# A change to a kernel

A Trainium2 kernel in raw Bass. Each change is traced through the code before it is run; then its result is given, and at the end why.

## The inputs

From the reference program:

~~~python
D_MODEL = 1024
BATCH = 1
SEQ = 512
DEPTH = 2
DEC_BATCH = 8
DEC_SEQ = 4
PAST_LEN = 4096
PAGE_SIZE = 128
N_MIXERS = 2
N_GLA = (DEPTH + 1) // 2
N_HGRN = DEPTH // 2
CHUNK = 64
GLA_HEADS = 4
GLA_KEY_DIM = D_MODEL // 2
GLA_VAL_DIM = D_MODEL
GLA_DK = GLA_KEY_DIM // GLA_HEADS
GLA_DV = GLA_VAL_DIM // GLA_HEADS
GLA_GATE_RANK = 16
GLA_GATE_NORM = 16.0
HGRN_EXPAND = 128
HGRN_HEADS = D_MODEL // HGRN_EXPAND
HGRN_F_DIM = D_MODEL
HGRN_I_DIM = D_MODEL
HGRN_DF = HGRN_F_DIM // HGRN_HEADS
HGRN_DI = HGRN_I_DIM // HGRN_HEADS
D_FF = 2816
PLE_DIM = 256
RMS_EPS = 1e-6
kernel_name = 'hybrid_gla_hgrn2_macaron_step'
_drawn_inputs = setup_inputs
def setup_inputs(seed: int = 0) -> dict:
    key = jax.random.key(seed)
    ks = iter(jax.random.split(key, 40))
    nrm = lambda shape, scale: jax.random.normal(next(ks), shape, jnp.float32) * scale
    gain = lambda shape: 1.0 + nrm(shape, 0.02)
    D = D_MODEL
    gla_in_w = 2 * GLA_KEY_DIM + 2 * GLA_VAL_DIM + GLA_GATE_RANK
    hgrn_in_w = 2 * HGRN_F_DIM + 2 * HGRN_I_DIM
    return {
        'x_prompt': nrm((BATCH, SEQ, D), 1.0),
        'x_sample': nrm((DEC_BATCH, DEC_SEQ, D), 1.0),
        'state_gla': nrm((N_GLA, DEC_BATCH, GLA_HEADS, GLA_DK, GLA_DV), 0.5),
        'state_hgrn': nrm((N_HGRN, DEC_BATCH, HGRN_HEADS, HGRN_DF, HGRN_DI), 0.5),
        'p_prompt': nrm((DEPTH, BATCH, SEQ, PLE_DIM), 1.0),
        'p_sample': nrm((DEPTH, DEC_BATCH, DEC_SEQ, PLE_DIM), 1.0),
        'ffn1_norm': gain((DEPTH, D)),
        'ffn1_w_gu': nrm((DEPTH, D, 2 * D_FF), D ** -0.5),
        'ffn1_w_down': nrm((DEPTH, D_FF, D), D_FF ** -0.5),
        'mix_norm': gain((DEPTH, D)),
        'gla_w_in': nrm((N_GLA, D, gla_in_w), D ** -0.5),
        'gla_w_gk_up': nrm((N_GLA, GLA_GATE_RANK, GLA_KEY_DIM), GLA_GATE_RANK ** -0.5),
        'gla_b_gk': nrm((N_GLA, GLA_KEY_DIM), 0.1),
        'gla_gn': gain((N_GLA, GLA_DV)),
        'gla_w_out': nrm((N_GLA, GLA_VAL_DIM, D), GLA_VAL_DIM ** -0.5),
        'hgrn_w_in': nrm((N_HGRN, D, hgrn_in_w), D ** -0.5),
        'hgrn_gn': gain((N_HGRN, HGRN_DI)),
        'hgrn_w_out': nrm((N_HGRN, HGRN_I_DIM, D), HGRN_I_DIM ** -0.5),
        'hgrn_lower_bounds': nrm((DEPTH, HGRN_F_DIM), 0.1),
        'ffn2_norm': gain((DEPTH, D)),
        'ffn2_w_gu': nrm((DEPTH, D, 2 * D_FF), D ** -0.5),
        'ffn2_w_down': nrm((DEPTH, D_FF, D), D_FF ** -0.5),
        'ple_norm': gain((DEPTH, D)),
        'ple_w_gate': nrm((DEPTH, D, D), D ** -0.5),
        'ple_w_proj': nrm((DEPTH, PLE_DIM, D), PLE_DIM ** -0.5),
        'final_norm': gain((D,)),
    }
def setup_inputs(seed=0):
    import zlib
    import numpy as np
    out = dict(_drawn_inputs(seed))
    spreads = {}
    factors = {'ffn1_norm': 3.729,
     'gla_gn': 15.034,
     'hgrn_gn': 57.296,
     'ffn2_norm': 6.566,
     'ple_norm': 64.0,
     'final_norm': 7.773}
    for name, (base, spread) in spreads.items():
        noise = np.random.default_rng([zlib.crc32(name.encode()), seed]).standard_normal(out[name].shape)
        drawn = base * np.exp(spread * noise) if base else spread * noise
        out[name] = __import__('jax').numpy.asarray(drawn.astype(out[name].dtype))
    for name, factor in factors.items():
        out[name] = (out[name] * factor).astype(out[name].dtype)
    return out
~~~

## The kernel

This version passes the check below. Parts that the changes do not touch are left out, as marked.

~~~python
from contextlib import ExitStack
import concourse.bass as bass
from concourse import mybir
ALU = mybir.AluOpType
ACT = mybir.ActivationFunctionType
F32 = mybir.dt.float32
F32R = mybir.dt.float32r
U32 = mybir.dt.uint32
P = 128
D = 1024
KT_D = D // P
T_PROMPT = 512
N_SEQ, T_SEQ = 8, 4
T_SAMPLE = N_SEQ * T_SEQ
T = T_PROMPT + T_SAMPLE
HALF = T // 2
# ... lines 17 to 41 left out
LASTTILE = T - P
# ... lines 43 to 79 left out
        self.feat0 = [0, 9, 17, 29][gi]
# ... lines 81 to 85 left out
        self.norm = 1 if self.gla else 5
# ... lines 87 to 107 left out
def build(nc, a, o):
    with ExitStack() as ctx:
        _build(nc, a, o, ctx)
def _build(nc, a, o, ctx):
    def sb(name, shape, dt=F32, where=ctx):
        return where.enter_context(nc.sbuf_tensor(name, shape, dt))
    ps = ctx.enter_context(nc.psum_tensor("ps", [P, 8, 512], F32))
    psf = ps[:].rearrange("p b n -> p (b n)")
    H = sb("h_resid", [P, KT_D, T])
    UH = sb("u_high", [P, KT_D, T], F32R)
    UL = sb("u_low", [P, KT_D, T], F32R)
    RAW = sb("w_raw", [P, RING, UNIT])
# ... lines 120 to 125 stand in the diff
    seqmask = sb("seqmask", [P, 2, REP])
    SEL = sb("sample_rows", [P, 2, T_SAMPLE])
    vecs = sb("vectors", [P, VROWS])
    lbd = sb("lbd", [P, 6, KT_D])
    consts = sb("consts", [P, 2])
# ... lines 131 to 136 stand in the diff
    DECS = sb("decay_seq", [P, 4, N_SEQ])
    with ExitStack() as region:
        HH = sb("hid_high", [P, NF, T], F32R, region)
        HL = sb("hid_low", [P, NF, T], F32R, region)
    with ExitStack() as region:
        sb("al6_free", [P, NF * T - 4 * 512 - 8 * KH * HALF], F32, region)
        SUM = sb("w_sums", [P, 4, 512], F32, region)
        TD = sb("u_diffs", [P, 4, 2, KH * HALF], F32R, region)
        HID = sb("hidden", [P, NF, T], F32, region)
    with ExitStack() as region:
        sb("al7_free", [P, NF * T - 8 * KH * HALF], F32, region)
        TDF = sb("u_diffs_full", [P, 4, 2, KH * HALF], F32, region)
    with ExitStack() as region:
        sb("al8_free", [P, 2 * NF * T - 5 * D], F32, region)
        XIN = sb("x_tok", [P, 5, D], F32, region)
    with ExitStack() as region:
        YF = sb("y_feat", [P, KT_D, T], F32, region)
        YT = sb("y_tok", [P, 5, D], F32, region)
    with ExitStack() as region:
# ... lines 156 to 161 left out
    with ExitStack() as region:
        OHB = sb("o_high_b", [P, 4, T], F32R, region)
    with ExitStack() as region:
# ... lines 165 to 175 left out
    with ExitStack() as region:
        for nm, w in (("al_q", 4 * T), ("al_k", 4 * T), ("al_g", 4 * T), ("al_v", 5 * VCOLS), ("al_at", 16 * P),
                      ("al_ats", 4 * T_SAMPLE), ("al_og", KT_D * T)):
            sb(nm, [P, w], F32, region)
# ... lines 180 to 183 left out
    with ExitStack() as region:
        for nm, w in (("al3_q", 4 * T), ("al3_k", 4 * T), ("al3_g", 4 * T), ("al3_v", 5 * VCOLS), ("al3_at", 16 * P),
                      ("al3_ats", 4 * T_SAMPLE)):
            sb(nm, [P, w], F32, region)
        OL = sb("o_low", [P, KT_D, T], F32R, region)
    with ExitStack() as region:
        sb("al2_q", [P, 4 * T], F32, region)
        ORS = sb("head_rstd", [P, 4, T], F32, region)
    with ExitStack() as region:
        for nm, w in (("al4_q", 4 * T), ("al4_k", 4 * T), ("al4_g", 4 * T), ("al4_v", 5 * VCOLS)):
            sb(nm, [P, w], F32, region)
        OHA = sb("o_high_a", [P, 4, T], F32R, region)
    with ExitStack() as region:
        for nm, w in (("al5_q", 4 * T), ("al5_k", 4 * T), ("al5_g", 4 * T), ("al5_v", 5 * VCOLS)):
            sb(nm, [P, w], F32, region)
# ... lines 199 to 202 left out
        return 2 * (e % 4) + e // 4 if e < 8 else 8
    gn = vecs[:, ROW_GN:ROW_GN + 3]
    bgk = vecs[:, ROW_BGK:ROW_BGK + 4]
# ... lines 206 to 212 stand in the diff
        "gd_ln k_made gate_made q_made kt_zero wup_zero k0_made diff_made ek_made eq_made kt_made qt_made lvl_mm lvl_out "
        "diag_mm diag_out sdiag_out slvl_out chunk_exp qin_made ksuf_made ksuf_exp kdec_made dec_made "
        "kd_turned kds_turned vec_turned vec_made kd_out u_mm s_made kmask_made us_mm snew_made o_mm os_mm "
# ... lines 216 to 221 left out
    def pair(b):
        return ps[:, b:b + 2, 0:HALF]
# ... lines 224 to 254 left out
    def sample_of(t, gr, h):
        t0 = gr.NH * T_PROMPT + h * T_SAMPLE
# ... lines 257 to 277 left out
    def p_sample_col(kt):
        return HALF + 32 + kt * T_SAMPLE
    T3, T2, T1, T4 = range(4)
    S3, S1, S2, S4 = range(4)
    P7 = ssq[:, 0:HALF]
# ... lines 283 to 293 left out
        return per * (NK * F + k) + i
    def prod_no(F, k, i):
# ... lines 296 to 302 stand in the diff
    block = ctx.enter_context(nc.Block())
    @block.sync
    def _(sp):
# ... lines 306 to 350 left out
        def store_states(gr):
# ... lines 352 to 354 left out
            sp.dma_start(out_p[0, 0, gr.h0:gr.h0 + gr.NH].rearrange("h k v -> k h v"),
                         ST[:, 3, :].rearrange("p (h v) -> p h v", h=gr.NH)).then_inc(s["out_state"], 16)
            for half in range(2):
                sp.wait_ge(s["snew_made"], N_SEQ * gr.gi + 4 * half + 4)
                for h in range(gr.NH):
                    sp.dma_start(out_s[0, 4 * half:4 * half + 4, gr.h0 + h].rearrange("b k v -> k b v"),
                                 S0[:, 4 * half:4 * half + 4, h * gr.V:(h + 1) * gr.V]).then_inc(s["out_state"], 16)
# ... lines 362 to 386 left out
        def ple(l):
            n = START["ple", l]
            for i, m in enumerate(PLE_ORDER):
# ... lines 390 to 394 left out
                if i == 3:
                    sp.wait_ge(s["h_done"], 8 * (4 * l + 3) + 8)
# ... lines 397 to 411 left out
        sp.wait_ge(s["out_state"], 16 * N_STATE[4])
    @block.tensor
    def _(pe):
# ... lines 415 to 419 left out
        def products(slot, nk, k0, kt_total, bank, xh, xl, m0=0, kw=P, before=None, w0=0, cut=HALF, read=None):
            for k in range(nk):
# ... lines 422 to 424 left out
                for part, (wk, x) in enumerate((("h", xh), ("h", xl), ("l", xh))):
                    for hf, (t0, t1) in enumerate(((0, cut), (cut, T))):
                        mm = pe.matmul(ps[:, bank + hf, 0:t1 - t0], weights(slot, w0 + k, wk, m0, P, kw),
                                       x[:, kk - w0, t0:t1],
# ... lines 429 to 432 left out
        def wait_u(e):
            def before(kk):
                pe.wait_ge(s["u_done"], 8 * e + kk + 1)
            return before
        def vectors():
            pe.wait_ge(s["const_dma"], 16 * (N_VEC_LOADS - 1))
            pe.wait_ge(s["h_done"], 8)
# ... lines 440 to 455 stand in the diff
            down = base + UP_UNITS
            def chunk(f):
                bank = 4 * f
                if f == 0 and e == 0:
                    pe.wait_ge(s["h_done"], 5)
                elif f == 0:
# ... lines 462 to 475 stand in the diff
                    if e == 0 and f == 1 and up == 0:
                        pe.wait_ge(s["vec_made"], 2)
            def block_of(x, kh, th):
                return lambda k: x[:, kh * KH + k, th * HALF:(th + 1) * HALF]
            def diff(t):
                return [lambda k, p=p: TD[:, t, p, k * HALF:(k + 1) * HALF] for p in range(2)]
            def product(h, xh, xl, bank, start):
                for k in range(KH):
                    for part, (w, x) in enumerate(((WH, xh), (WH, xl), (WL, xh))):
                        mm = pe.matmul(ps[:, bank, 0:HALF], half_slot(w, base, h)[:, k * P:(k + 1) * P], x(k),
# ... lines 486 to 523 left out
            def down_tile(i, m4, first):
                if first:
                    pe.wait_ge(s["prod_out"], nth(F, 4, NK - 2 if m4 < 2 else NK - 1, 4))
                else:
                    pe.wait_ge(s["h_done"], 8 * (e + 1) + m4 + 1)
                for u, (k0, k1) in enumerate(DOWN_KT):
# ... lines 530 to 541 left out
        def feature_tile(gr, j, n):
            e = gr.norm
            b = gr.feat_bank(j)
            if j < 2 and gr.g == 0:
# ... lines 546 to 553 stand in the diff
                if gr.g == 1:
                    pe.wait_ge(s["snew_made"], N_SEQ * gr.gi)
                    pe.wait_ge(s["var_ln"], 2 * gr.gi)
                else:
                    pe.wait_ge(s["feat_out"], gr.feat0 + 1)
            elif j == gr.nfeat + 1:
                pe.wait_ge(s["v_out"], 5 * gr.gi + 2)
            elif j == gr.nfeat + 2:
                pe.wait_ge(s["v_out"], 5 * gr.gi + 5)
# ... lines 563 to 568 stand in the diff
            elif gr.g == 1 and j == 1:
                pe.wait_ge(s["var_ln"], 2 * gr.gi - 1)
            unit_ready(n)
# ... lines 572 to 578 stand in the diff
            for j in range(gr.nfeat):
                feature_tile(gr, j, n)
                n += 1
# ... lines 582 to 598 left out
        def values(gr, u, n):
            unit_ready(n)
            for c in range(5):
                t0 = c * P if c < 4 else LASTTILE
                if u == 0 and c == 0:
                    pe.wait_ge(s["feat_out"], gr.feat0 + gr.nfeat + 1)
# ... lines 605 to 616 left out
        def diagonal(gr):
            gi = gr.gi
            pe.wait_ge(s["feat_out"], gr.feat0 + gr.nfeat)
# ... lines 620 to 662 left out
        def gk(gr, heads):
            for h in heads:
                if h == 0:
                    pe.wait_ge(s["w_gkup_in"], 16)
                pe.wait_ge(s["feat_out"], gr.feat0 + (1, 2, 4, 5)[h])
# ... lines 668 to 671 left out
        def mix(gr):
# ... lines 673 to 688 left out
            pe.wait_ge(s["feat_out"], gr.feat0 + gr.nfeat + 2)
# ... lines 690 to 703 left out
            pe.wait_ge(s["feat_out"], gr.feat0 + gr.nfeat + 4)
# ... lines 705 to 764 left out
        def out_proj(l):
# ... lines 766 to 788 left out
            for m in range(2, KT_D):
# ... lines 790 to 792 left out
                else:
                    pe.wait_ge(s["h_done"], 8 * e + {2: 1, 3: 2, 4: 3, 6: 4, 7: 4}[m])
# ... lines 795 to 803 left out
        def ple(l):
            n = START["ple", l]
            e = 4 * l + 3
            for i, m in enumerate(PLE_ORDER):
                unit_ready(n + i)
                if m is not None:
                    if m == 0:
                        pe.wait_ge(s["h_done"], 8 * e + 6)
                    elif 2 <= m < 6:
                        pe.wait_ge(s["p_out"], 8 * l + m + 3)
                    elif m >= 6:
                        pe.wait_ge(s["ple_t"], 8 * l + m - 3)
# ... lines 816 to 822 stand in the diff
                        for c in range(4):
                            turn_chunk(ps[:, 6 + kt, c * P:(c + 1) * P], PIN[:, c, kt * P:(kt + 1) * P], c)
# ... lines 825 to 830 stand in the diff
                            pe.wait_ge(s["p_lo"], 2 * l + 2)
                            pe.wait_ge(s["rstd_done"], e + 1)
# ... lines 833 to 838 left out
        def turn(src, m, bank):
            for c in range(4):
# ... lines 841 to 847 stand in the diff
        pe.wait_ge(s["x_in"], 16)
        for m in range(KT_D):
# ... lines 850 to 856 left out
            if m >= 4:
                pe.wait_ge(s["h_done"], m - 3)
            turn(XIN, m, 2 * (m % 4)).then_inc(s["x_turned"], 1)
# ... lines 860 to 879 left out
        pe.wait_ge(s["ssq_added"], 8 * 8 + 7)
        for i, sums in enumerate((ssq, tU)):
            if i:
                pe.wait_ge(s["sq_done"], 8 * 8 + 8)
            pe.wait_ge(s["ssq_turned"], i + 1)
            for c in range(5):
                cols = P if c < 4 else T_SAMPLE
                t0 = (2 * i + c // 2) * P
# ... lines 888 to 890 left out
        mm.then_inc(s["norm_mm"], 1)
        for c in range(3, 5):
            if c == 3:
                pe.wait_ge(s["ln_done"], N_LN)
# ... lines 895 to 900 left out
    def _(act):
        def high(n):
# ... lines 903 to 910 left out
            act.activation(WH[:, slot, :], RAW[:, slot, :], ACT.Copy).then_inc(s["hi_made"], 1)
        def square_out(e, m):
            act.wait_ge(s["h_done"], 8 * e + m + 1)
            act.wait_ge(s["ssq_added"], 8 * e + m - 1)
            act.activation((tG, tU)[m % 2][:, :], H[:, m, :], ACT.Square).then_inc(s["sq_done"], 1)
        def scaled_out(m):
            act.activation(YF[:, m, :], H[:, m, :], ACT.Copy, scale=gain_of(8, m)).then_inc(s["y_even"], 1)
            act.wait_ge(s["y_even"], m + 1)
            act.activation(odd_chunks(YF[:, m, :]), odd_chunks(H[:, m, :], -1), ACT.Copy, scale=gain_of(8, m))\
               .then_inc(s["y_made"], 1)
        def high_out(e, m):
            act.activation(UH[:, m, :], H[:, m, :], ACT.Copy, scale=gain_of(e, m)).then_inc(s["uh_done"], 1)
        def tile_out(e, m, mc):
            act.wait_ge(s["h_done"], m + (8 * e + 1))
            if not isinstance(m, int) or 8 * e + m >= 2:
                act.wait_ge(s["ssq_added"], m + (8 * e - 1))
            if not isinstance(m, int):
                act.wait_ge(s["pool_const"], 1)
            if e < 8:
                act.activation(flat_of(UH, m), flat_of(H, m), ACT.Copy,
                               scale=gain_of(e, m)).then_inc(s["uh_done"], 1)
            act.activation((tG, tU)[mc % 2][:, :], flat_of(H, m), ACT.Square).then_inc(s["sq_done"], 1)
        def gain_of(e, m):
            return gains[:, gain_row(e), m:m + 1] if isinstance(m, int) else \
# ... lines 935 to 943 stand in the diff
            if by_token:
                act.activation(rstdT[:, :], rstdT[:, :], ACT.Exp, scale=-0.5)
            act.activation(rstd[:, :], rstd[:, :], ACT.Exp, scale=-0.5).then_inc(s["rstd_done"], 1)
        def ffn(F):
# ... lines 948 to 957 left out
            def high_rows(k):
                g = wait_raw(k, 0)
                wait_free(k, "P2", 0)
                act.activation(half_slot(WH, base, 0, 2), RAW[:, g, :], ACT.Copy).then_inc(s["sum_hi"], 1)
            def high_sum2(k):
                wait_free(k, "P6", 2)
                act.wait_ge(s["sums_made"], nth(F, 3, k, 2))
                act.activation(half_slot(WH, base, 4), SUM[:, S2, :], ACT.Copy).then_inc(s["sum_hi"], 1)
            def high_sums(k):
                wait_free(k, "P5", 1)
                act.wait_ge(s["sums_made"], nth(F, 3, k, 1))
                act.activation(half_slot(WH, base, 2, 2), SUM[:, S3:S1 + 1, :].rearrange("p i n -> p (i n)"), ACT.Copy)\
                   .then_inc(s["sum_hi"], 1)
            def high_corner(k):
                u = wait_raw(k, 1)
                wait_free(k, "P4", 3)
                act.activation(half_slot(WH, base, 6), RAW[:, u, 512:1024], ACT.Copy).then_inc(s["sum_hi"], 1)
            def high_sum4(k):
                wait_free(k, "P3", 2)
                act.wait_ge(s["sums_made"], nth(F, 3, k, 3))
                act.activation(half_slot(WH, base, 5), SUM[:, S4, :], ACT.Copy).then_inc(s["sum_hi"], 1)
            def part_copy(k, i):
# ... lines 980 to 983 left out
                act.activation(ps[:, b + 1, 0:HALF], ps[:, b, 0:HALF], ACT.Copy).then_inc(s["part_copied"], 1)
            def part7(k):
# ... lines 986 to 988 left out
                act.activation(P7, ps[:, 4 * (k % 2) + 3, 0:HALF], ACT.Copy).then_inc(s["part_copied"], 1)
            def up_out(f):
# ... lines 991 to 993 left out
                act.wait_ge(s["pool_const"], 1)
                act.activation(halves(tU[:, :]), pair(4 * f + 2), ACT.Copy, scale=-1.0).then_inc(s["up_evicted"], 1)
            def silu(f):
# ... lines 997 to 1000 left out
                act.activation(tG[:, :], tG[:, :], ACT.Silu).then_inc(s["silu_done"], 1)
            def hid_high(f):
# ... lines 1003 to 1007 left out
                act.activation(HH[:, f, :], HID[:, f, :], ACT.Copy).then_inc(s["hid_hi"], 1)
            high(base + 2)
            high(base + 3)
            for i in range(KH):
                act.wait_ge(s["h_done"], 8 * e + i + 1)
                act.activation(SUM[:, i, 0:HALF], H[:, i, 0:HALF], ACT.Copy, scale=gain_of(e, i)).then_inc(s["b11_made"], 1)
# ... lines 1014 to 1019 left out
            for i, (t, sign) in enumerate(((T1, -1.0), (T2, -1.0), (T3, 1.0), (T4, -1.0))):
                act.wait_ge(s["diff_u"], 16 * F + 4 * i + 4)
                act.activation(TD[:, t, 0, :], TDF[:, t, 1, :], ACT.Copy, scale=sign).then_inc(s["diff_hi"], 1)
# ... lines 1023 to 1107 left out
        def queries(gr, h0, h1):
            act.wait_ge(s["feat_out"], gr.feat0 + 4 + h1)
# ... lines 1110 to 1113 left out
        def values_out(gr, tiles):
            act.wait_ge(s["mm_units"], gr.v_unit + 4)
            act.wait_ge(s["rstd_done"], gr.norm + 1)
# ... lines 1117 to 1124 left out
        def level_queries(gr, l):
# ... lines 1126 to 1130 left out
            elif gi:
                act.wait_ge(s["out_state"], 16 * N_STATE[gi])
# ... lines 1133 to 1172 left out
        def gate_end(gr):
# ... lines 1174 to 1182 left out
            act.activation(ex, ex, ACT.Ln, bias=consts[:, 1:2]).then_inc(s["gd_ln"], 1)
            act.wait_ge(s["kx_made"], k)
            act.activation(kk, kk, ACT.Exp).then_inc(s["k_made"], 1)
        def log_sigmoid_tail(gr, x):
# ... lines 1187 to 1193 left out
            act.activation(ex, ex, ACT.Ln, bias=consts[:, 1:2]).then_inc(s["gate_ln"], 1)
        def mix(gr):
# ... lines 1196 to 1213 left out
            act.wait_ge(s["feat_out"], gr.feat0 + gr.nfeat + 4)
# ... lines 1215 to 1217 left out
            act.activation(SQ, ps[:, 2:4, :], ACT.Copy).then_inc(s["sq_out"], 1)
# ... lines 1219 to 1230 left out
            if gr.g == 1:
                act.wait_ge(s["og_made"], 2 * gi)
                act.wait_ge(s["og_made_p"], 2 * gi)
                for j in (0, 2):
                    act.activation(OHA[:, j:j + 2, :], OG[:, j:j + 2, :], ACT.Copy).then_inc(s["out_hi"], 1)
# ... lines 1236 to 1239 left out
            act.activation(ORS[:, 0:NH, T_PROMPT:T], ps[:, 1, P:P + NH * T_SAMPLE].rearrange("p (h t) -> p h t", h=NH),
                           ACT.Ln, bias=consts[:, 0:1], scale=1.0 / gr.V).then_inc(s["var_ln"], 1)
# ... lines 1242 to 1244 left out
        def out_high(l):
            for j in range(4):
# ... lines 1247 to 1249 left out
                act.activation(OHB[:, j, :], OG[:, 4 + j, :], ACT.Copy).then_inc(s["out_hi"], 1)
# ... lines 1251 to 1256 left out
        def ple(l):
# ... lines 1258 to 1262 left out
            for i, m in enumerate(PLE_ORDER):
# ... lines 1264 to 1266 left out
                if m == 0:
                    norm(e)
                    for kt in range(2):
                        act.wait_ge(s["p_feat"], 2 * (2 * l + kt + 1))
                        act.activation(PH[:, kt, :], PT[:, kt, :], ACT.Copy).then_inc(s["p_hi"], 1)
# ... lines 1272 to 1287 left out
            if l == 0:
                next_high((KT_D - 2,))
                act.wait_ge(s["mm_units"], n + len(PLE_ORDER))
                act.wait_ge(s["h_done"], 8 * (e + 1) + KT_D)
# ... lines 1292 to 1305 left out
        act.wait_ge(s["pool_const"], 1)
        def x_out(m):
            act.wait_ge(s["x_turned"], m + 1)
            act.wait_ge(s["h_done"], m)
            act.activation(H[:, m, :], psf[:, 1024 * (m % 4):1024 * (m % 4) + T], ACT.Copy).then_inc(s["h_done"], 1)
        def square(c):
            rows = P if c < 4 else T_SAMPLE
            x = XIN[0:rows, c, :]
            act.activation(x, x, ACT.Square, accum_out=rstdT[0:rows, c:c + 1]).then_inc(s["sq_done"], 4 if c == 4 else 1)
        def square_sums(c):
            rows = P if c < 4 else T_SAMPLE
            turn = mirror if c % 2 else ident
            act.activation(tG[0:rows, c * P:c * P + rows], turn[0:rows, 0:rows], ACT.Copy, scale=rstdT[0:rows, c:c + 1])\
               .then_inc(s["ssq_added"], 4 if c == 4 else 1)
        for m in range(KT_D):
# ... lines 1321 to 1324 left out
            act.wait_ge(s["h_done"], m + 1)
# ... lines 1326 to 1328 left out
        def token_sums():
# ... lines 1330 to 1332 left out
            act.wait_ge(s["sq_done"], 8)
            for c in range(5):
                square_sums(c)
        def lower_bounds():
# ... lines 1337 to 1341 left out
            act.activation(lbd[:, 5, :], lbd[:, 2, :], ACT.Ln, bias=consts[:, 1:2]).then_inc(s["lb_c"], 1)
# ... lines 1343 to 1353 left out
        act.wait_ge(s["norm_mm"], 9)
        act.activation(rstdT[:, 0:4], ps[:, 6, 0:4], ACT.Ln, bias=consts[:, 0:1], scale=1.0 / D).then_inc(s["ln_done"], 1)
        act.activation(rstdT[0:T_SAMPLE, 4:5], ps[0:T_SAMPLE, 6, 4:5], ACT.Ln, bias=consts[0:T_SAMPLE, 0:1], scale=1.0 / D)\
           .then_inc(s["ln_done"], 1)
        act.wait_ge(s["ln_done"], N_LN)
        act.activation(rstdT[:, 0:4], rstdT[:, 0:4], ACT.Exp, scale=-0.5).then_inc(s["rstd_done"], 1)
        act.activation(rstdT[0:T_SAMPLE, 4:5], rstdT[0:T_SAMPLE, 4:5], ACT.Exp, scale=-0.5).then_inc(s["rstd_done"], 1)
        act.wait_ge(s["rstd_done"], 10)
        for c in (1, 3):
            act.wait_ge(s["y_turned"], c + 1)
            act.activation(YT[:, c, :], psf[:, 1024 * c:1024 * c + D], ACT.Copy, scale=rstdT[:, c:c + 1]).then_inc(s["y_out_a"], 1)
    @block.vector
    def _(dve):
        def low(n):
            slot = n % RING
            dve.wait_ge(s["hi_made"], n + 1)
            dve.tensor_tensor(WL[:, slot, :], RAW[:, slot, :], WH[:, slot, :].bitcast(F32), ALU.subtract)\
               .then_inc(s["lo_made"], 1)
# ... lines 1372 to 1377 stand in the diff
            dve.wait_ge(s["uh_done"], m + (8 * e + 1))
            sc = gains[:, gain_row(e), m:m + 1] if isinstance(m, int) else gains[:, gain_row(e), bass.ds(m, 1)]
            dve.scalar_tensor_tensor(out=flat_of(UL, m), in0=flat_of(H, m), scalar=sc,
                                     in1=flat_of(UH, m).bitcast(F32), op0=ALU.mult, op1=ALU.subtract)\
               .then_inc(s["u_done"], 1)
        def ffn(F):
            base, e = START["ffn", F], 2 * F
            t1, t2 = slice(0, HALF), slice(HALF, T)
            def gate_out(f):
# ... lines 1387 to 1389 left out
                dve.wait_ge(s["rstd_done"], e + 1)
                dve.tensor_tensor(halves(tG[:, :]), pair(4 * f), halves(rstd[:, :]), ALU.mult).then_inc(s["tg_done"], 1)
            def diffs():
                def td(t, i):
                    return TDF[:, t, 1, i * HALF:(i + 1) * HALF]
                for i in range(KH):
# ... lines 1396 to 1401 stand in the diff
                                             in1=td(T1, i), op0=ALU.mult, op1=ALU.subtract).then_inc(s["diff_u"], 1)
                for i in range(KH):
                    dve.wait_ge(s["diff_u"], 16 * F + 4 + i + 1)
                    dve.tensor_tensor(td(T3, i), td(T2, i), SUM[:, i, 0:HALF], ALU.subtract).then_inc(s["diff_u"], 1)
                for i in range(KH):
                    dve.scalar_tensor_tensor(out=td(T4, i), in0=H[:, KH + i, t1], scalar=gains[:, gain_row(e), KH + i:KH + i + 1],
                                             in1=td(T2, i), op0=ALU.mult, op1=ALU.subtract).then_inc(s["diff_u"], 1)
            def diff_low(i, t, sign):
                dve.wait_ge(s["diff_u"], 16 * F + 16)
                dve.wait_ge(s["diff_hi"], 4 * F + i + 1)
                dve.scalar_tensor_tensor(out=TD[:, t, 1, :], in0=TDF[:, t, 1, :], scalar=sign,
                                         in1=TD[:, t, 0, :].bitcast(F32), op0=ALU.mult, op1=ALU.subtract)\
                   .then_inc(s["diff_lo"], 1)
            def sums(k):
# ... lines 1416 to 1447 left out
            def out11(k):
                dve.wait_ge(s["hid_mul"], NF * F + PLAIN + k)
                dve.wait_ge(s["prod_mm"], prod_no(F, k, "P2"))
                dve.tensor_tensor(tG[:, t1], ps[:, 4 * (k % 2), 0:HALF], rstd[:, t1], ALU.mult).then_inc(s["prod_out"], 1)
            def out22(k):
# ... lines 1453 to 1455 left out
                dve.tensor_tensor(tU[:, t2], ps[:, b + 1, 0:HALF], P7, ALU.add).then_inc(s["prod_out"], 1)
            def out21(k):
                b = 4 * (k % 2)
                dve.wait_ge(s["prod_mm"], prod_no(F, k, "P4"))
                dve.tensor_tensor(tU[:, t1], ps[:, b + 2, 0:HALF], P7, ALU.add).then_inc(s["prod_out"], 1)
            def out12(k):
                dve.wait_ge(s["prod_mm"], prod_no(F, k, "P3"))
                dve.tensor_tensor(tG[:, t2], ps[:, 4 * (k % 2) + 1, 0:HALF], rstd[:, t2], ALU.mult).then_inc(s["prod_out"], 1)
            def last_hidden():
# ... lines 1465 to 1467 left out
                dve.tensor_tensor(HID[:, NF - 1, :], tG[:, :], tU[:, :], ALU.mult).then_inc(s["hid_mul"], 1)
            def hid_low(f):
                dve.wait_ge(s["hid_hi"], NF * F + f + 1)
                dve.tensor_tensor(HL[:, f, :], HID[:, f, :], HH[:, f, :].bitcast(F32), ALU.subtract).then_inc(s["hid_done"], 1)
# ... lines 1472 to 1528 left out
            for m in range(KT_D):
# ... lines 1530 to 1537 left out
                dve.tensor_tensor(tile_of(H, m), pair(b), tile_of(H, m), ALU.add).then_inc(s["h_done"], 1)
                tile_low(e + 1, m)
        def feature_out(gr, j, n, dst, scale=None):
            dve.wait_ge(s["mm_units"], n + 1)
            dve.wait_ge(s["rstd_done"], gr.norm + 1)
            src = pair(gr.feat_bank(j))
            if scale is None:
                dve.tensor_tensor(halves(dst), src, halves(rstd[:, :]), ALU.mult).then_inc(s["feat_out"], 1)
            else:
                dve.scalar_tensor_tensor(out=halves(dst), in0=src, scalar=scale, in1=halves(rstd[:, :]),
                                         op0=ALU.mult, op1=ALU.mult).then_inc(s["feat_out"], 1)
        def head_out(gr, j, n, t, h, scale):
            dve.wait_ge(s["mm_units"], n + 1)
            dve.wait_ge(s["rstd_done"], gr.norm + 1)
# ... lines 1552 to 1558 left out
            ins.then_inc(s["feat_out"], 1)
# ... lines 1560 to 1567 left out
        def features(gr):
# ... lines 1569 to 1577 left out
            for j, (dst, h, scale) in enumerate(dests):
# ... lines 1579 to 1585 left out
                    n += 1
                    continue
# ... lines 1588 to 1593 stand in the diff
                    dve.wait_ge(s["og_made"], 2 * gr.gi)
                    dve.wait_ge(s["og_made_p"], 2 * gr.gi)
# ... lines 1596 to 1728 left out
        def gate_key(gr):
            dve.wait_ge(s["c_made"], gr.gi - 1)
            dve.tensor_tensor(K[:, :], G[:, :], K[:, :], ALU.subtract).then_inc(s["kx_made"], 1)
# ... lines 1732 to 1746 left out
        def mix(gr):
# ... lines 1748 to 1752 left out
            dve.tensor_tensor(view(EX, 0, [(2 * P, 2 * NH), (P, 2), (1, P)]), view(G, P - 1, [(2 * P, 2 * NH), (1, 2), (0, P)]),
                              view(G, 0, [(2 * P, 2 * NH), (P, 2), (1, P)]), ALU.subtract).then_inc(s["ksuf_made"], 1)
# ... lines 1755 to 1823 left out
        def out_low(l, i, k0, k1):
            dve.wait_ge(s["out_hi"], 6 * l + i + 1)
            hi = OHA[:, k0:k1, :] if k0 < 4 else OHB[:, k0 - 4:k1 - 4, :]
            dve.tensor_tensor(OL[:, k0:k1, :], OG[:, k0:k1, :], hi.bitcast(F32), ALU.subtract).then_inc(s["out_lo"], 1)
        def out_proj(l):
# ... lines 1829 to 1832 left out
            for m in range(KT_D):
# ... lines 1834 to 1837 left out
                dve.tensor_tensor(tile_of(H, m), pair(OUT_BANKS[m]), tile_of(H, m), ALU.add).then_inc(s["h_done"], 1)
# ... lines 1839 to 1841 left out
        def ple(l):
            e, n = 4 * l + 3, START["ple", l]
            def residual(m):
# ... lines 1845 to 1847 left out
                dve.tensor_tensor(H[:, m, :], H[:, m, :], GT[:, m, :], ALU.add).then_inc(s["h_done"], 1)
            for i, m in enumerate(PLE_ORDER):
                last = l == 0 and m == KT_D - 1
# ... lines 1851 to 1856 stand in the diff
                        dve.tensor_copy(PT[:, kt, T_PROMPT:T], ps[:, 1, p_sample_col(kt):p_sample_col(kt) + T_SAMPLE])\
                           .then_inc(s["p_feat"], 1)
                if m is not None:
# ... lines 1860 to 1869 left out
                    dve.wait_ge(s["rstd_done"], e + 1)
                    dve.tensor_tensor(halves(GT[:, m, :]), pair(2 * (m % 4)), halves(rstd[:, :]), ALU.mult).then_inc(s["ple_t"], 1)
                    if m == 0:
                        for kt in range(2):
                            dve.wait_ge(s["p_hi"], 2 * l + kt + 1)
                            dve.tensor_tensor(PL[:, kt, :], PT[:, kt, :], PH[:, kt, :].bitcast(F32), ALU.subtract).then_inc(s["p_lo"], 1)
# ... lines 1876 to 1885 left out
            residual(KT_D - 1)
            for m in range(KT_D - 2, KT_D):
                tile_low(e + 1, m)
# ... lines 1889 to 1894 stand in the diff
                dve.wait_ge(s["h_done"], m)
            dve.tensor_copy(H[:, m, :], psf[:, 1024 * (m % 4):1024 * (m % 4) + T]).then_inc(s["h_done"], 1)
# ... lines 1897 to 1899 left out
        for m in range(KT_D):
            if m % 2 and m + 1 < KT_D:
                x_out(m + 1)
            dve.wait_ge(s["h_done"], m + 1)
# ... lines 1904 to 1909 left out
        dve.tensor_tensor(lbd[:, 0, :], lbr[:, 0, :], lbr[:, 1, :], ALU.subtract).then_inc(s["lb_a"], 1)
# ... lines 1911 to 1916 left out
        def bounds():
            dve.wait_ge(s["lb_a"], 2)
            dve.wait_ge(s["lb_c"], 1)
            dve.scalar_tensor_tensor(out=LLB, in0=lbd[:, 4, :], scalar=0.0, in1=lbd[:, 5, :], op0=ALU.min, op1=ALU.subtract)\
               .then_inc(s["lb_done"], 1)
            dve.scalar_tensor_tensor(out=L1M, in0=lbd[:, 0, :], scalar=0.0, in1=lbd[:, 5, :], op0=ALU.min, op1=ALU.subtract)\
# ... lines 1923 to 1934 left out
        dve.wait_ge(s["ssq_added"], 8 * 8 + 7)
        dve.tensor_copy(rstd[:, 0:2 * P].rearrange("p (a t) -> p a t", a=2), odd_chunks(ssq[:, :], -1)).then_inc(s["ssq_turned"], 1)
        dve.wait_ge(s["sq_done"], 8 * 8 + 8)
        dve.tensor_copy(rstd[:, 2 * P:4 * P].rearrange("p (a t) -> p a t", a=2), odd_chunks(tU[:, :], -1)).then_inc(s["ssq_turned"], 1)
        dve.wait_ge(s["rstd_done"], 10)
# ... lines 1940 to 1945 left out
    def _(pool):
        def square_in(e, m, mc, first):
            pool.wait_ge(s["sq_done"], m + (8 * e + 1))
            if first:
                pool.tensor_copy(ssq[:, :], (tG, tU)[mc % 2][:, :]).then_inc(s["ssq_added"], 1)
            else:
                pool.wait_ge(s["ssq_added"], m + 8 * e)
                pool.tensor_tensor(ssq[:, :], ssq[:, :], (tG, tU)[mc % 2][:, :], ALU.add).then_inc(s["ssq_added"], 1)
# ... lines 1954 to 1956 left out
        def ffn(F):
            for f in range(NF - 1):
# ... lines 1959 to 1963 left out
                pool.tensor_tensor(HID[:, f, :], tG[:, :], tU[:, :], ALU.mult).then_inc(s["hid_mul"], 1)
            squares(2 * F + 1)
        def mix(gr):
            gi, NH = gr.gi, gr.NH
            if gr.g == 0:
                pool.wait_ge(s["h_done"], 8 * gr.norm + 8)
            if gr.has_r:
                pool.memset(WUP, 0.0).then_inc(s["wup_zero"], 1)
# ... lines 1972 to 1978 stand in the diff
            for l in range(LEVELS):
                n, L = LEVELS * gi + l, 1 << l
# ... lines 1981 to 1983 left out
                if l == 0:
                    pool.wait_ge(s["feat_out"], gr.feat0 + gr.nfeat)
# ... lines 1986 to 2004 left out
        pool.memset(tG[:, 4 * P:T], 0.0).then_inc(s["tail_zero"], 1)
        pool.memset(consts[:, 0:1], EPS).then_inc(s["pc"], 1)
        pool.memset(consts[:, 1:2], 1.0).then_inc(s["pool_const"], 1)
        pool.wait_ge(s["pc"], 6)
        pool.affine_select(out=ident[:, :], in_=ident[:, :], compare_op=ALU.not_equal, fill=1.0, base=0,
                           pattern=[[-1, P]], channel_multiplier=1).then_inc(s["ident_made"], 1)
        pool.affine_select(out=mirror[:, :], in_=mirror[:, :], compare_op=ALU.not_equal, fill=1.0, base=1 - P,
                           pattern=[[1, P]], channel_multiplier=1).then_inc(s["ident_made"], 1)
# ... lines 2013 to 2033 left out
        for l in range(2):
# ... lines 2035 to 2038 left out
            pool.wait_ge(s["out_state"], 16 * N_STATE[2 * l + 2])
# ... lines 2040 to 2063 left out
~~~

## The check

Each version is built for the chip and then run in the instruction-level simulator with its race detector on. The run must end, and the outputs must be finite and agree with the reference within bounds. A version can fail by a data race, a semaphore race, a deadlock, NaN or inf, wrong values, a read of memory that it has not written, or a refusal by the build. The simulator fills memory that was never written with NaN and refuses most reads of bytes that still belong to an earlier tile.

## Change 1, to the kernel above

~~~diff
--- before.py
+++ after.py
@@ -120,6 +120,8 @@
     WH = sb("w_high", [P, RING, UNIT], F32R)
     WL = sb("w_low", [P, RING, UNIT], F32R)
     ident = sb("ident", [P, P])
+    with ExitStack() as region:
+        ONES = sb("ones_r", [P, P], F32R, region)
     ones = sb("ones", [P, P])
     mirror = sb("mirror", [P, P])
     masks = sb("masks", [P, LEVELS, 2, 64])
@@ -131,6 +133,8 @@
     rstd = sb("rstd", [P, T])
     rstdT = sb("rstd_tok", [P, 5])
     ssq = sb("ssq", [P, T])
+    with ExitStack() as region:
+        SSQ_PARTS = [sb(nm, [P, T], F32R, region) for nm in ("ssq_high", "ssq_low")]
     tG = sb("t_gate", [P, T])
     tU = sb("t_up", [P, T])
     DEC = sb("decay_chunk", [P, 4, NCH])
@@ -206,7 +210,7 @@
     lbr = vecs[:, ROW_LB:VROWS].rearrange("p (l m) -> p l m", m=KT_D)
     names = (
         "raw0 raw1 raw2 raw3 hi_made lo_made mm_units pc masks_made tail_zero const_dma norm_in x_in x_in0 x_in1 x_in2 x_in3 w_gkup_in p_in s0_in out_y "
-        "out_state dve_const pool_const ident_made x_turned h_done uh_done sq_done u_done ssq_added norm_mm "
+        "out_state dve_const pool_const ident_made x_turned h_done uh_done sq_done u_done ssq_added ssq_hi ssq_lo norm_mm "
         "b11_made diff_u diff_hi diff_lo sums_made sum_hi sum_lo prod_mm part_copied prod_out down_scaled "
         "ln_done rstd_done tg_done up_evicted silu_done hid_mul hid_hi hid_done feat_out v_out lb_a lb_b lb_c "
         "lb_done gk_mm x_out x_made gate_abs gate_exp gate_ln ls_made c_made kx_made gd_made gd_abs gd_exp "
@@ -296,7 +300,7 @@
         n = 7 * k + {"P1": 0, "P6": 2, "P2": 3, "P7": 4, "P5": 5, "P4": 6, "P3": 8}[i]
         return 7 * NK * F + min(max(n, 1), 7 * NK)
     def norm_bank(e):
-        return 4 if e else 2
+        return (2, 4, 6, 4, 6, 6, 6, 4)[e]
     SAMPLE_PART = 3
     def part_no(j):
         return j + 1 if j < 2 else j + 2
@@ -440,16 +444,22 @@
             pe.transpose(ps[:, 7, 0:VROWS], ROWS, ident[0:VROWS, 0:VROWS]).then_inc(s["vec_turned"], 1)
         def norm(e, by_token=False):
             pe.wait_ge(s["ssq_added"], 8 * e + 8)
-            pe.wait_ge(s["h_done"], 8 * e + 7)
             if e == 0:
+                pe.wait_ge(s["h_done"], 7)
                 pe.wait_ge(s["up_evicted"], 1)
-            sums = ssq if e else tG
-            for hf in range(2):
-                mm = pe.matmul(ps[:, norm_bank(e) + hf, 0:HALF], ones[:, :], sums[:, hf * HALF:(hf + 1) * HALF], start=True, stop=True)
+                for hf in range(2):
+                    mm = pe.matmul(ps[:, norm_bank(e) + hf, 0:HALF], ones[:, :], tG[:, hf * HALF:(hf + 1) * HALF], start=True, stop=True)
+            else:
+                pe.wait_ge(s["h_done"], 8 * e + 8)
+                pe.wait_ge(s["ssq_lo"], e)
+                for i, x in enumerate(SSQ_PARTS):
+                    for hf in range(2):
+                        mm = pe.matmul(ps[:, norm_bank(e) + hf, 0:HALF], ONES[:, :], x[:, hf * HALF:(hf + 1) * HALF],
+                                       start=(i == 0), stop=(i == 1))
             if by_token:
                 for c in range(5):
                     t0 = c * P if c < 4 else LASTTILE
-                    mm = pe.matmul(ps[:, 4, 300 + c:301 + c], ssq[:, t0:t0 + P], ones[:, 0:1], start=True, stop=True)
+                    mm = pe.matmul(ps[:, norm_bank(e), 300 + c:301 + c], ssq[:, t0:t0 + P], ones[:, 0:1], start=True, stop=True)
             mm.then_inc(s["norm_mm"], 1)
         def ffn(F):
             base, e = START["ffn", F], 2 * F
@@ -462,14 +472,14 @@
                     pe.wait_ge(s["h_done"], 8 * e + 6)
                 else:
                     pe.wait_ge(s["h_done"], 8 * e + 8)
-                    if e:
-                        pe.wait_ge(s["rstd_done"], e + 1)
                 for up in range(2):
                     n = base + 2 * f + up
+                    if f and up and e:
+                        pe.wait_ge(s["rstd_done"], e + 1)
                     unit_ready(n)
                     products(n % RING, KT_D, 0, KT_D, bank + 2 * up, UH, UL,
                              before=wait_u(e) if f == 0 else None).then_inc(s["mm_units"], 1)
-                    if up == 0 and f == (0 if e else 1):
+                    if (f, up) == ((0, 1) if e else (1, 0)):
                         norm(e)
                     if e == 0 and f == 0 and up == 0:
                         vectors()
@@ -546,8 +556,6 @@
                 pe.wait_ge(s["h_done"], 8 * e + 6)
             elif gr.g == 0 and j == 2:
                 pe.wait_ge(s["h_done"], 8 * e + 8)
-                pe.wait_ge(s["rstd_done"], e + 1)
-                pe.wait_ge(s["feat_out"], gr.feat0 + j - 1)
             elif j == gr.nfeat:
                 if gr.has_r:
                     pe.wait_ge(s["x_out"], 1)
@@ -563,6 +571,8 @@
             elif j == gr.nfeat + 3:
                 pe.wait_ge(s["feat_out"], gr.feat0 + j)
             elif 2 <= j < gr.nfeat:
+                if j == 3:
+                    pe.wait_ge(s["rstd_done"], e + 1)
                 pe.wait_ge(s["feat_out"], gr.feat0 + j - 1)
             elif gr.g == 1 and j == 0:
                 pe.wait_ge(s["sq_out"], gr.gi)
@@ -572,7 +582,7 @@
             products(n % RING, KT_D, 0, KT_D, b, UH, UL,
                      before=wait_u(e) if j == 0 and gr.g == 0 else None,
                      cut=T_PROMPT // 2 if gr.has_r <= j < gr.nfeat else HALF).then_inc(s["mm_units"], 1)
-            if j == 0 and gr.g == 0:
+            if j == 1 and gr.g == 0:
                 norm(e, True)
         def features(gr):
             n = gr.start
@@ -816,7 +826,6 @@
                     products((n + i) % RING, KT_D, 0, KT_D, 2 * (m % 4), UH, UL, before=wait_u(e) if m == 0 else None,
                              read=s["u_free"] if l == 0 and m == KT_D - 1 else None).then_inc(s["mm_units"], 1)
                 if m == 0:
-                    norm(e)
                     pe.wait_ge(s["p_in"], 32 * (l + 1))
                     pe.wait_ge(s["h_done"], 8 * e + 8)
                     for kt in range(2):
@@ -825,6 +834,7 @@
                         mm = pe.transpose(ps[:, 1, p_sample_col(kt):p_sample_col(kt) + T_SAMPLE],
                                           PIN[0:T_SAMPLE, 4, kt * P:(kt + 1) * P], ident[0:T_SAMPLE, 0:T_SAMPLE])
                     mm.then_inc(s["p_turned"], 1)
+                    norm(e)
                 if m is None:
                     for j in range(4 * (i - 2), 4 * (i - 2) + 4):
                         if j == 0:
@@ -841,7 +851,7 @@
                 turn_chunk(psf[:, bank * 512 + c * P:bank * 512 + (c + 1) * P], src[:, c, m * P:(m + 1) * P], c)
             return pe.transpose(psf[:, bank * 512 + 4 * P:bank * 512 + 4 * P + T_SAMPLE],
                                 src[0:T_SAMPLE, 4, m * P:(m + 1) * P], ident[0:T_SAMPLE, 0:T_SAMPLE])
-        pe.wait_ge(s["dve_const"], 1)
+        pe.wait_ge(s["dve_const"], 2)
         for i in range(20):
             pe.matmul(ps[:, 5, 0:P], ones[:, :], ones[:, :], start=True, stop=True)
         pe.wait_ge(s["ident_made"], 2)
@@ -935,9 +945,12 @@
                 gains[:, gain_row(e), bass.ds(m, 1)]
         def norm(e, by_token=False):
             act.preload_act_table_set("natural_log_exp_and_others")
+            if e:
+                act.wait_ge(s["ssq_added"], 8 * e + 8)
+                act.activation(SSQ_PARTS[0][:, :], ssq[:, :], ACT.Copy).then_inc(s["ssq_hi"], 1)
             act.wait_ge(s["norm_mm"], e + 1)
             if by_token:
-                act.activation(rstdT[:, :], ps[:, 4, 300:305], ACT.Ln, bias=consts[:, 0:1], scale=1.0 / D).then_inc(s["ln_done"], 1)
+                act.activation(rstdT[:, :], ps[:, norm_bank(e), 300:305], ACT.Ln, bias=consts[:, 0:1], scale=1.0 / D).then_inc(s["ln_done"], 1)
             act.activation(halves(rstd[:, :]), pair(norm_bank(e)), ACT.Ln, bias=consts[:, 0:1], scale=1.0 / D).then_inc(s["ln_done"], 1)
             done = e + 1 + (e > 0) + (e > 4)
             act.wait_ge(s["ln_done"], done)
@@ -1372,6 +1385,9 @@
         def ahead(n):
             if n + 2 < N_UNITS:
                 low(n + 2)
+        def ssq_low(e):
+            dve.wait_ge(s["ssq_hi"], e)
+            dve.tensor_tensor(SSQ_PARTS[1][:, :], ssq[:, :], SSQ_PARTS[0][:, :].bitcast(F32), ALU.subtract).then_inc(s["ssq_lo"], 1)
         def tile_low(e, m):
             if e == 8:
                 return
@@ -1396,6 +1412,8 @@
                     dve.wait_ge(s["b11_made"], 4 * F + i + 1)
                     dve.scalar_tensor_tensor(out=td(T1, i), in0=H[:, i, t2], scalar=gains[:, gain_row(e), i:i + 1],
                                              in1=SUM[:, i, 0:HALF], op0=ALU.mult, op1=ALU.subtract).then_inc(s["diff_u"], 1)
+                if e:
+                    ssq_low(e)
                 for i in range(KH):
                     dve.wait_ge(s["diff_u"], 16 * F + i + 1)
                     dve.scalar_tensor_tensor(out=td(T2, i), in0=H[:, KH + i, t2], scalar=gains[:, gain_row(e), KH + i:KH + i + 1],
@@ -1588,6 +1606,8 @@
                 if not gr.gla and j == 7:
                     gate_end(gr)
                 ahead(n)
+                if gr.g == 0 and j == 0:
+                    ssq_low(gr.norm)
                 if gr.gi == 1 and j == 1:
                     log_sigmoid(gr)
                 if gr.g == 1 and j == 0:
@@ -1851,6 +1871,7 @@
                 if not last:
                     ahead(n + i)
                 if m == 0:
+                    ssq_low(e)
                     dve.wait_ge(s["p_turned"], l + 1)
                     for kt in range(2):
                         dve.tensor_copy(PT[:, kt, 0:T_PROMPT], ps[:, 6 + kt, :]).then_inc(s["p_feat"], 1)
@@ -1889,6 +1910,8 @@
             if l == 0:
                 ahead(n + len(PLE_ORDER) - 1)
         dve.memset(ones[:, :], 1.0).then_inc(s["dve_const"], 1)
+        dve.wait_ge(s["dve_const"], 1)
+        dve.tensor_copy(ONES[:, :], ones[:, :]).then_inc(s["dve_const"], 1)
         def x_out(m):
             dve.wait_ge(s["x_turned"], m + 1)
             if m:
@@ -1972,7 +1995,7 @@
                 pool.wait_ge(s["wup_zero"], 1)
                 pool.dma_start(KTb[P - 16:P, 1, 0:512], a["gla_w_gk_up"][0]).then_inc(s["w_gkup_in"], 16)
             if gr.g == 0:
-                pool.wait_ge(s["ssq_added"], 8 * gr.norm + 8)
+                pool.wait_ge(s["norm_mm"], gr.norm + 1)
             else:
                 pool.wait_ge(s["lvl_mm"], LEVELS * gi)
             pool.memset(tU[:, 0:P], 0.0).then_inc(s["kt_zero"], 1)
~~~

### Trace

1. Hunks in order.
 - ONES (F32R) is allocated in a closed region just before `ones`.
 - SSQ_PARTS, two F32R [P,T] tiles, are allocated in a closed region just before tG and tU.
 - New semaphores ssq_hi and ssq_lo.
 - norm_bank becomes (2,4,6,4,6,6,6,4)[e].
 - PE norm: for e>0, four F32R matmuls behind h_done 8e+8 and ssq_lo e. The by-token columns follow norm_bank.
 - PE ffn: norm moves to (0,1) for e>0, and rstd_done moves to `f and up and e`.
 - feature_tile: j==2 loses rstd_done and feat_out, j==3 gains rstd_done, and norm moves to j==1.
 - PE ple: norm moves behind the transposes.
 - Startup: dve_const is now awaited at 2.
 - ACT norm: copies ssq to the high part.
 - DVE: ssq_low is defined, then called in diffs, features and ple. ONES is copied from ones.
 - Pool mix: waits norm_mm instead of ssq_added before the tU memset.

2. Addresses. The region holding ONES closes, so `ones`, of equal size, takes the same bytes. After ssq, the two parts cover 2 x 544 x 4 = 4352 bytes, exactly tG and then tU. The high part is therefore tG and the low part is tU. SBUF use does not grow.

3. ONES. DVE does memset, `wait_ge(dve_const, 1)`, then a copy over identical bytes. The value 1.0 stays 1.0. The wait matters because the Trainium skill says the DRAIN does not make a same-engine read after write safe. PE waits for 2, which covers both its `ones` and `ONES` reads. Any other engine's reader of `ones` behind dve_const 1 is not printed.

4. Is tG free when ACT writes the high part? ACT waits `ssq_added >= 8e+8`. The pool increments that after reading (tG, tU)[mc % 2] for the eighth tile, so all squares have been consumed. DVE's tU write follows `ssq_hi >= e`, which follows the same point. Both parts read ssq, which the pool has finished writing. Counts: ACT increments ssq_hi once in each of norms 1 to 7, and DVE increments ssq_lo once at each of e = 1..7 (features g==0 gives 1 and 5, diffs 2, 4 and 6, ple 3 and 7). Each wait is met exactly by its own norm.

5. Who overwrites tG or tU before PE has read them? DVE `gate_out` waits rstd_done e+1, which follows norm_mm. The pool memset of `tU[:, 0:P]` would have raced under the old wait, and the new `norm_mm >= gr.norm+1` closes that. ACT `up_out` writes tU without a rstd_done wait in its printed lines. It is safe if ACT runs norm before up_out(0) when e>0. That call order lies in lines 1014 to 1107 and is not printed. The ssq_low call directly after the b11 loop matches an ACT norm directly after its b11 copies.

6. Could ssq be overwritten early? P7 and the next square_in write it. These depend on later products or on the next residual, and so follow rstd_done and norm_mm, which follow ssq_lo.

7. FFN banks. For e=2, 4 and 6 the norm writes banks 6 and 7, 272 columns each. It comes after up product (0,1) in banks 2 and 3. At f=1, up=0 writes banks 4 and 5 without rstd_done, which is disjoint. up=1 writes 6 and 7 behind `rstd_done >= e+1`, after ACT's Ln has read them. The preceding phase's evictions are covered by h_done 8e+8. For e=0 the old sequence is kept: h_done 7, up_evicted 1, bank 2, sums in tG.

8. Accumulation. Bank b takes i=0 with start, bank b+1 the same, then i=1 goes to each without start. No other group opens in either bank in between. The by-token matmuls start a group in columns 300 to 304 of the first bank afterwards. A start clears only bits, not data, per the Trainium skill's PSUM page, and the 272 sums are complete by then. Columns 0..271 and 300..304 are disjoint.

9. Mixer banks. The removed j==2 waits protected the norm pair. feat_bank's body is not printed. The old code used norm bank 4 with rstd_done at j==2. The new one puts bank 6 at e=5 and bank 4 at e=1, with rstd_done at j==3. That fits 2*j for tiles 0 and 1 and then 4 and 6 alternating: GLA gives 0,2,6,4 and HGRN gives 0,2,4,6. Under it tiles 0 to 2 and the norm occupy four different pairs, and j=3 takes the norm's pair after rstd_done. No printed line contradicts this. nfeat is at least 4, since the feat0 differences 9, 8 and 12 less four give 5, 4 and 8, so the j==3 wait is reached in every group.

10. Mixer deadlock question: does DVE reach ssq_low before blocking on rstd_done? It is issued after `ahead(n)` at j==0, ahead of the og_made wait. In ple the same place precedes the eviction. The branch ending `n += 1; continue` has an unprinted condition. If it caught j==0 it would skip the call, but nothing printed says so. PE's norm also needs product j=1 first, whose low half comes from the previous phase, two units on. ACT's norm needs only ssq_added and then norm_mm. No cycle appears.

11. FFN cycle check. DVE's T1 diffs need b11_made, which ACT issues earlier. ssq_low then needs ssq_hi. ACT's diff_hi for T1 needs diff_u 16F+4, issued before ssq_low. PE (0,1) needs u_done and unit base+1, both from before. That closes whether ACT's norm comes before or after the first diff_hi. After the T2 diff_hi it would block, a position the printed lines do not show.

12. Ple. PE order is product m=0, transposes, p_turned, norm. DVE runs ssq_low, then waits p_turned. ACT copies high, waits norm_mm, then waits p_feat. The transposes use banks 6, 7 and columns from 304 of bank 1, and the norm uses 4 and 5. `rstd_done >= e+1` at j==0 still stands before the p products. PE meets ssq_lo because DVE's call waits only for ssq_hi, which ACT posts before its wait on norm_mm.

13. Operands. The F32R moving width is 272 and the stationary is 128x128. ACT and DVE write the parts as F32R, and the DVE subtract reads the high part bitcast to F32, as low() does. Splitting the sum into high plus residual keeps its precision.

14. Weighing. No fault is established. The riskiest new access is the low part stored in tU while the pool and ACT also write tU. The norm_mm wait closes the pool side, and ACT's own wait on norm_mm closes the other if norm precedes up_out. The remaining doubt sits in unprinted call positions and feat_bank. The forecast is that the version should pass.

Verdict before the run: it passes the check (chance of passing: 75 in 100).

### Result

The version read memory that it had not written, or went out of bounds.

~~~text
RuntimeError: Attempt to read data for sbuf tensor ones (id: 14) accessed memory that's potentially conflicting with
  - ones_r (line 113, 
~~~

## Trying a fix

The message, cut after "(line 113,", refuses a read through `ones` (id 14) because its bytes may conflict with `ones_r`; line 113 is the allocating return in `sb`. The change closes the region of `ONES` before allocating `ones`, so both own the same 512 bytes per partition. DVE fills `ones`, then `tensor_copy(ONES[:, :], ones[:, :])` hands the bytes to `ones_r`; PE, behind `dve_const` 2, next multiplies with `ones`. Equal values do not restore ownership. `norm(0)` and the by-token columns read `ones` as well. A repair needs one owner for both views. A second tile would add 512 bytes in a crowded SBUF. Making `ones` a bitcast of `ONES`, with the fp32 fill in still unused `H`, serves every reader.

~~~diff
--- before.py
+++ after.py
@@ -121,7 +121,6 @@
     WL = sb("w_low", [P, RING, UNIT], F32R)
     ident = sb("ident", [P, P])
-    with ExitStack() as region:
-        ONES = sb("ones_r", [P, P], F32R, region)
-    ones = sb("ones", [P, P])
+    ONES = sb("ones_r", [P, P], F32R)
+    ones = ONES[:, :].bitcast(F32)
     mirror = sb("mirror", [P, P])
     masks = sb("masks", [P, LEVELS, 2, 64])
@@ -211,5 +210,5 @@
     names = (
         "raw0 raw1 raw2 raw3 hi_made lo_made mm_units pc masks_made tail_zero const_dma norm_in x_in x_in0 x_in1 x_in2 x_in3 w_gkup_in p_in s0_in out_y "
-        "out_state dve_const pool_const ident_made x_turned h_done uh_done sq_done u_done ssq_added ssq_hi ssq_lo norm_mm "
+        "out_state ones_set dve_const pool_const ident_made x_turned h_done uh_done sq_done u_done ssq_added ssq_hi ssq_lo norm_mm "
         "b11_made diff_u diff_hi diff_lo sums_made sum_hi sum_lo prod_mm part_copied prod_out down_scaled "
         "ln_done rstd_done tg_done up_evicted silu_done hid_mul hid_hi hid_done feat_out v_out lb_a lb_b lb_c "
@@ -1910,7 +1909,7 @@
             if l == 0:
                 ahead(n + len(PLE_ORDER) - 1)
-        dve.memset(ones[:, :], 1.0).then_inc(s["dve_const"], 1)
-        dve.wait_ge(s["dve_const"], 1)
-        dve.tensor_copy(ONES[:, :], ones[:, :]).then_inc(s["dve_const"], 1)
+        dve.memset(H[:, KT_D - 1, 0:P], 1.0).then_inc(s["ones_set"], 1)
+        dve.wait_ge(s["ones_set"], 1)
+        dve.tensor_copy(ONES[:, :], H[:, KT_D - 1, 0:P]).then_inc(s["dve_const"], 2)
         def x_out(m):
             dve.wait_ge(s["x_turned"], m + 1)
~~~

Every printed read of `ones` now names the tile that the F32R copy wrote, and SBUF use is unchanged. `x_out(7)` overwrites the scratch in `H` only after PE has passed `dve_const` 2, hence after the copy. The single increment of 2 also keeps a left-out wait for 1 safe. New risks are one more semaphore and a left-out use of `ones` that does not accept a view. The `tG` and `tU` aliases may still hide a second fault. Passing is more likely than not. Chance of passing: 77 in 100.

The patched version passed the check.

The run confirms that one tensor over these bytes satisfies the check (not run on a chip). Values and the order before PE's reads stay as before, so the patch quiets the check and ends the double naming. It gives up one semaphore and no overlap; its increment of 2 was not tested alone. "still unused `H`", "crowded SBUF" and "serves every reader" lean on left-out lines. A separate `ones_r` should also do if space allows, so a repair does not need one owner for both views; that was not run.

## Why change 1 failed

The deciding rule is in the check's text: most reads of bytes that still belong to an earlier tile are refused. Before the change these bytes had one name, for the fill and for every printed read.

On a chip both names are the same bytes holding 1.0 before and after the copy, and PE waits for the second increment, so only the checker objects (not run).

The trace in hindsight. Step 3 went wrong in its conclusion, not in its values or its order. It stated "a copy over identical bytes. The value 1.0 stays 1.0", and let PE's wait for 2 cover "both its `ones` and `ONES` reads". That treats sharing as a question of values and order. It never asked under which name the bytes were last written, although step 2 was about shared addresses and had said that `ones` "takes the same bytes".

The printed lines were enough, with the loop of 20 matmuls as PE's first printed read after the copy; the message as shown does not name the instruction that was refused. The tG and tU aliases in the same change do not break this rule in the printed lines, and the patched version passed with them in place. Step 9 guessed a bank formula for code that is not printed, and step 14 ranked tU as the riskiest access while the failure lay at startup.

To carry over. When a change puts a second tensor name over live bytes, list for each read the name of the last write. Equal values and correct semaphores do not satisfy a checker that tracks which tensor owns the bytes.
